# A change to a kernel

A Trainium2 kernel in raw Bass. Each change is traced through the code before it is run; then its result is given, and at the end why.

## The inputs

From the reference program:

~~~python
D_MODEL = 2048
BATCH = 1
SEQ = 256
DEPTH = 1
MIX_WIDTH = D_MODEL
RWKV_WIDTH = MIX_WIDTH // 2
RWKV_HEAD = 64
RWKV_HEADS = RWKV_WIDTH // RWKV_HEAD
DECAY_LORA = 64
AAA_LORA = 64
GATE_LORA = 160
RWKV_LN_EPS = 64e-5
ATT_WIDTH = MIX_WIDTH - RWKV_WIDTH
ATT_HEAD = 128
ATT_HEADS = ATT_WIDTH // ATT_HEAD
ATT_KV_HEADS = 2
IDX_HEADS = 16
IDX_HEAD = 64
TOPK_MAX = 256
Q_BLOCK = 128
ROPE_THETA = 500000.0
N_MEM = 256
CROSS_HEADS = 4
CROSS_HEAD = 128
D_FF = 4 * D_MODEL
NORM_EPS = 1e-5
RWKV_SPLITS = (RWKV_WIDTH, RWKV_WIDTH, RWKV_WIDTH, DECAY_LORA, AAA_LORA, GATE_LORA)
ATT_SPLITS = (ATT_WIDTH, ATT_KV_HEADS * ATT_HEAD, ATT_KV_HEADS * ATT_HEAD,
              IDX_HEADS * IDX_HEAD, IDX_HEAD, IDX_HEADS)
RWKV_COLS = sum(RWKV_SPLITS)
ATT_COLS = sum(ATT_SPLITS)
IN_COLS = RWKV_COLS + ATT_COLS
GRID_W = 64
CTX_LEN = 256
N_MIXERS = 3
N_MOD = 6
EPS = 1e-6
NEG_INF = -1e30
D_FF_2 = 5632
FFN_CONV = 3
CHUNK = 128
A_WIDTH = 2 * D_MODEL
A_GROUPS = 16
NA_HEADS = 16
def setup_inputs(seed=0):
    out = dict(first_inputs(seed))
    for name, value in second_inputs(seed + 1).items():
        if name != "x":
            out[name + "_2"] = value
    return out
def setup_inputs(seed=0):
    import zlib
    import numpy as np
    out = dict(_drawn_inputs(seed))
    spreads = {}
    factors = {'a0': 3.11,
     'k_k': 3.615,
     'lnx_w': 5.928,
     'lnx_b': 6.297,
     'norm_cross': 8.0,
     'norm_mem': 8.0,
     'norm_mlp': 7.546,
     'ffn_conv_b_2': 5.219}
    for name, (base, spread) in spreads.items():
        noise = np.random.default_rng([zlib.crc32(name.encode()), seed]).standard_normal(out[name].shape)
        drawn = base * np.exp(spread * noise) if base else spread * noise
        out[name] = jnp.asarray(drawn.astype(out[name].dtype))
    for name, factor in factors.items():
        out[name] = (out[name] * factor).astype(out[name].dtype)
    return out
~~~

## The kernel

This version passes the check below. Parts that the changes do not touch are left out, as marked.

~~~python
from contextlib import ExitStack
import numpy as np
import concourse.bass as bass
from concourse import mybir
F32 = mybir.dt.float32
F32R = mybir.dt.float32r
I32 = mybir.dt.int32
U8 = mybir.dt.uint8
ALU = mybir.AluOpType
ACT = mybir.ActivationFunctionType
AX_X = mybir.AxisListType.X
P = 128
T = 256
D = 2048
DC = D // P
RW = 1024
RWT = RW // P
CH = 64
FF2 = 5632
FF2C = FF2 // P
AWC = 4096 // P
RING = 4
SLOT = 1024
EPS_1 = 1e-5
EPS_2 = 1e-6
EPS_HEAD = 64e-5
THETA = 500000.0
ATT_SCALE = 128 ** -0.5
IDX_SCALE = 16 ** -0.5 * 64 ** -0.5
ADA_MLP = 128
ADA_UO = 64
ADA_V = 32
COL = {}
_n = 0
for _name, _w in [("spare", 24), ("norm_mix", DC), ("norm_cross", DC), ("norm_mem", DC), ("norm_mlp", DC), ("norm_final", DC),
                  ("norm_g0", DC), ("norm_g1", DC), ("final_g", DC), ("c", DC), ("ada_b", 96), ("g_v", AWC),
                  ("conv", FF2C * 8), ("mu", 27), ("w0", RWT), ("a0", RWT), ("k_k", RWT), ("k_a", RWT),
                  ("r_k", RWT), ("lnx_w", RWT), ("lnx_b", RWT), ("inv_freq", 2), ("i64", CH),
                  ("omu", 27)]:
    COL[_name] = _n
    _n += _w
NPAR = _n
NT = 48
# ... lines 44 to 49 stand in the diff
class Steps:
    def __init__(self, sems, names):
        self.sems, self.names, self.next = sems, names.split(), [0] * len(sems)
    def wait(self, eng, g, i, name):
        eng.wait_ge(self.sems[g], len(self.names) * i + self.names.index(name) + 1)
    def done(self, ins, g, name):
        assert self.names[self.next[g]] == name, (self.names[self.next[g]], name)
        self.next[g] = (self.next[g] + 1) % len(self.names)
        ins.then_inc(self.sems[g], 1)
def make_mixers(nc, at, sem, A, K, e):
    proj, par, col, one, ps, ident, act_in = (e[x] for x in "proj par col one ps ident act_in".split())
    apart, preload = e["apart"], e["preload"]
    O1, O2, O3 = e["O_HI"], e["O_ACT"] + 16 * K, e["O_KV"]
    lanes = range(2)
    def lane(name, shape, off, stride):
        return [at(f"{name}{g}", shape, off + g * stride) for g in lanes]
    OR, OA, OT0 = e["O_RAW"], e["O_ADA"], e["O_ACT"] + 4 * K
    OS = O2 + 11 * K + 640
    lwa0 = at("lwa0", [P, 2, 4, P], e["O_ACT"])
    lwa1 = at("lwa1", [P, 6, 4, P], OR)
    lwa = lambda n, k: lwa0[:, n, k, :] if n < 2 else lwa1[:, n - 2, k, :]
    def sets(name, shape, off, first):
        return [at(f"{name}{q}", shape, first[q] if q < 2 else OR + 12 * K + 9 * K * (q - 2) + off) for q in range(4)]
    ar = sets("ar", [P, 2, T], 0, (OA, OA + 2 * K))
    bk = sets("bk", [P, 2, T], 2 * K, (OA + 4 * K, OA + 6 * K))
    gg = sets("gg", [P, T], 5 * K, (O3 + 5 * K + 512, OS))
    bo = sets("bo", [P, T], 6 * K, (OS + K, OS + 2 * K))
    e1 = sets("e1", [P, 4, CH + 1], 7 * K, (O3 + 6 * K + 512, OS + 3 * K))
    rk = sets("rk", [P, 8], 7 * K + 1088, (e["O_HL"] + 9 * K + 768, e["O_HL"] + 9 * K + 800))
    W = 9 * K
    OP = OR + 36 * K
    def temps(name, shape, early, early_stride, late, late_stride):
        first, rest = lane(name + "_", shape, early, early_stride), lane(name, shape, late, late_stride)
        return [first, rest, rest, rest]
    tb = temps("tb", [P, 2, T], OT0, 6 * K, OP, W)
    kk = temps("kk", [P, T], OT0 + 2 * K, 6 * K, OP + 2 * K, W)
    aa = temps("aa", [P, T], OT0 + 3 * K, 6 * K, OP + 3 * K, W)
    sg = temps("sg", [P, T], OT0 + 4 * K, 6 * K, OP + 4 * K, W)
    cs = temps("cs", [P, T], OT0 + 5 * K, 6 * K, OP + 5 * K, W)
    am = temps("am", [P, T], O2, 4 * K, OP + 6 * K, W)
    kq = temps("kq", [P, T], O2 + K, 4 * K, OP + 7 * K, W)
    bp = temps("bp", [P, T], O2 + 2 * K, 4 * K, OP + 8 * K, W)
# ... lines 92 to 165 left out
    def sync(sp):
        for g in lanes:
            sp.wait_ge(YD.sems[g], RWKV_ALL)
# ... lines 169 to 187 left out
    def early_swaps(sp, stream):
        stream(0, 16)
        sp.wait_ge(rt_zero, 3)
        sp.wait_ge(e["evac_done"], 8 + 4)
        for a in (0, CH):
            sp.dma_start(kd[a:a + CH, 0, :], proj[0:CH, T_KI, 1:TW]).then_inc(kd_in, 16)
            for to, fr in ((0, 8), (8, 0)):
                sp.dma_start(kd[a + to:a + to + 8, 1, :], proj[fr:fr + 8, T_KI, 1:TW]).then_inc(kd_in, 16)
        stream(16, 28)
        sp.wait_ge(e["evac_done"], 8 + 8)
        swap_rows(sp, "r0", T_QI)
        swap_rows(sp, "r1", T_QI + 2)
    def gpsimd(pool):
# ... lines 201 to 222 left out
        for q in range(4):
            link(pool.tensor_scalar(ang, tp[:, 2, :], col("inv_freq", q // 2), None, ALU.mult))
# ... lines 225 to 263 left out
    def spread_bank(i, g):
# ... lines 265 to 267 left out
    def squares_k_a(act, i):
        for g in lanes:
# ... lines 270 to 272 left out
            PA.done(act.activation(kq[i][g][:, :], tiles(n)[1], ACT.Square, scale=col("k_k", n)), g, "kq")
    def gate_a(act, i):
        for g in lanes:
            PT.wait(act, g, i, "g")
            PA.done(act.activation(gg[2 * (i % 2) + g][:, :], bank(i, g, "g")[:, T:2 * T], ACT.Copy), g, "gg")
# ... lines 278 to 282 left out
    def sigmoids_a(act, i):
        for g in lanes:
            n = 2 * i + g
            PT.wait(act, g, i, "wa")
            PA.done(act.activation(sg[i][g][:, :], bank(i, 0, "wa")[:, g * T:(g + 1) * T], ACT.Sigmoid, bias=col("w0", n)), g, "sg")
            PA.done(act.activation(aa[i][g][:, :], bank(i, 1, "wa")[:, g * T:(g + 1) * T], ACT.Sigmoid, bias=col("a0", n)), g, "aa")
    def key_gain_a(act, i):
        for g in lanes:
            n = 2 * i + g
            PA.wait(act, g, i, "aa")
            PA.done(act.activation(am[i][g][:, :], aa[i][g][:, :], ACT.Identity, scale=col("k_a", n), bias=omka[:, n:n + 1]),
                    g, "am")
    def decays_a(act, i):
        for g in lanes:
            q = 2 * (i % 2) + g
            PD.wait(act, g, i, "cs")
            PA.done(act.activation(e1[q][:, :, 1:CH + 1], chunks(cs[i][g][:, :]), ACT.Exp, scale=-C_HALF), g, "e1")
            PA.done(act.activation(e2[i][g][:, :], cs[i][g][:, :], ACT.Exp, scale=C_HALF), g, "e2")
    def turned_a(act, i):
        for g in lanes:
            PT.wait(act, g, i, "tr")
            PA.done(act.activation(aw[i][g][:, :, :, 0:CH], by_head(bank(i, g, "tr")[:, 0:T]), ACT.Copy), g, "ta")
            PA.done(act.activation(tm[i][g][:, 0, :, :], bank(i, g, "tr")[:, T:2 * T].rearrange("p (a b) -> p a b", a=2),
                                   ACT.Copy), g, "tb")
            PA.done(act.activation(tm[i][g][:, 1:3, :, :], bank(i, g, "tv").rearrange("p (a b c) -> p a b c", a=2, b=2),
                                   ACT.Copy), g, "tc")
    def scalar(act, split_first):
# ... lines 310 to 312 left out
        def unit(i):
            for g in lanes:
                CA.done(act.activation(xx[g][:, :, :, :].rearrange("p a b c -> p (a b) c"),
                                       i64.unsqueeze(1).to_broadcast([P, 8, CH]), ACT.Copy), g, "ey")
        def applied_v(i):
            for g in lanes:
                CT.wait(act, g, i, "w")
                CA.done(act.activation(aw[i][g][:, :, :, CH:P], ps[:, 4 * g + 2, 0:T].rearrange("p (h b f) -> p h b f", h=2, b=2),
                                       ACT.Copy), g, "zw")
        def product(i, lv):
            for g in lanes:
                CT.wait(act, g, i, f"p{lv}")
                CA.done(act.activation(pp[g][:, :, :], ps[:, 4 * g, 0:T].rearrange("p (a b) -> p a b", a=4), ACT.Copy),
                        g, f"c{lv}")
        def applied(i):
            for g in lanes:
                CT.wait(act, g, i, "au")
                CA.done(act.activation(pa[g][:, :, :, :], ps[:, 4 * g, :].rearrange("p (a b c) -> p a b c", a=2, b=2),
                                       ACT.Copy), g, "ac")
            for g in lanes:
                CD.wait(act, g, i, "r2")
                CA.done(act.activation(swap(y1[g][:, :]), ps[:, 4 * g + 1:4 * g + 3, P:T].rearrange("p c (b t) -> p c b t", b=2),
                                       ACT.Copy), g, "y1")
# ... lines 336 to 342 left out
        def high(i):
            for g in lanes:
                for z in lanes:
                    YD.wait(act, z, i, "yg")
                YA.done(act.activation(act_in[:, 2 * i + g, 0:T], yq[g][:, :], ACT.Copy), g, "hi")
# ... lines 348 to 389 left out
        def turned_copy(k):
# ... lines 391 to 393 left out
            HA.done(act.activation(pt[k % 2][:, :, :], ps[:, 4 * (k % 2) + 1, 0:384].rearrange("p (a b) -> p a b", a=3),
                                   ACT.Copy), 0, f"pc{k}")
        def head(k):
            HT.wait(act, 0, 0, f"o{k}")
            HA.done(act.activation(act_in[:, 8 + k, 0:T], ps[:, 4 * (k % 2), 0:T], ACT.Copy), 0, f"h{k}")
# ... lines 399 to 402 left out
        for g in lanes:
            act.wait_ge(YD.sems[g], RWKV_ALL)
# ... lines 405 to 414 left out
    def index_scalar(act, n):
# ... lines 416 to 429 left out
        if n == 70:
            ID.wait(act, 0, 0, "k0q")
            act.wait_ge(e["sh_done"], MIXED.index(T_K + 1) + 1)
# ... lines 433 to 445 left out
        if n == 63:
            IT.wait(act, 0, 0, "vt")
            IA.done(act.activation(proj[:, T_VA:T_VA + 2, 1:TW], ps[:, 1, :].rearrange("p (a b) -> p a b", a=2), ACT.Copy),
# ... lines 449 to 452 left out
    def index_vector(dve, n):
# ... lines 454 to 499 left out
        if n == 72:
            dve.wait_ge(mk_in, 32)
            dve.tensor_scalar(omka, col("k_a", 0, RWT), -1.0, 1.0, ALU.mult, ALU.add).then_inc(pre_d, 1)
# ... lines 503 to 513 left out
        if n == 88:
            dve.wait_ge(e["sh_done"], MIXED.index(T_R + 1) + 1)
            bonus_d(dve, 0)
        if n == 94:
            dve.wait_ge(e["sh_done"], MIXED.index(T_V + 1) + 1)
# ... lines 519 to 633 left out
    def key_d(dve, i):
        for g in lanes:
            n = 2 * i + g
            PT.wait(dve, g, i, "rb")
            pd(dve, i, g, "kk", dve.scalar_tensor_tensor(kk[i][g][:, :], tiles(n)[1], col("k_k", n), bank(i, g, "rb")[:, 0:T],
# ... lines 639 to 643 left out
    def bonus_d(dve, i):
        for g in lanes:
# ... lines 646 to 648 left out
            pd(dve, i, g, "bp", dve.scalar_tensor_tensor(bp[i][g][:, :], tiles(n)[0], col("r_k", n), tb[i][g][:, 1, :],
# ... lines 650 to 671 left out
    def vector(dve, split_first):
# ... lines 673 to 745 left out
        def normed(i):
            for g in lanes:
# ... lines 748 to 750 left out
                yd_(i, g, "yn", dve.scalar_tensor_tensor(y, y, col("lnx_w", n), spread_bank(i, g), ALU.mult, ALU.mult), True)
                yd_(i, g, "yo", dve.scalar_tensor_tensor(y, y, col("lnx_b", n), bo[q][:, :], ALU.add, ALU.add), True)
# ... lines 753 to 894 left out
    def tensor(pe):
# ... lines 896 to 1026 left out
        def inverse(i):
            for g in lanes:
                YD.wait(pe, g, i, "vi")
                YT.done(spread(pe, spread_bank(i, g), rv[g][:, 4:8]), g, "vb")
# ... lines 1031 to 1113 left out
    return dict(sync=sync, early_swaps=early_swaps, gpsimd=gpsimd, scalar=scalar, vector=vector, tensor=tensor, loads=loads,
                late_loads=late_loads, lora_act=lora_act, index_scalar=index_scalar,
                index_vector=index_vector, index_tensor=index_tensor, lo=HD.sems[0], lo_all=len(HD.names))
def schedule(loop, iters, lens, split, evac, primed=0, ahead=None, aside=None, tail_first=False, early=None, first=None):
    S, R = sum(lens), RING + 1
# ... lines 1119 to 1173 left out
        self.n0, self.g0, self.lens, self.iters, self.S = n0, g0, lens, iters, sum(lens)
# ... lines 1175 to 1184 left out
def build(nc, A, out):
# ... lines 1186 to 1188 left out
    def sems(names):
        return [sem(x) for x in names.split()]
# ... lines 1191 to 1200 left out
    O_RAW, O_HI, O_LO, O_XN, O_ACT, O_P = 16 * K, 32 * K, 48 * K, 64 * K, 96 * K, 128 * K
# ... lines 1202 to 1204 left out
    O_TMP = O_PAR + (NPAR * 4 + 31) // 32 * 32
    h = at("h", [P, DC, T], 0)
# ... lines 1207 to 1209 left out
    xn = at("xn", [P, DC, 2 * T], O_XN, F32R)
    act_in = at("act_in", [P, DC, 2 * T], O_ACT, F32R)
# ... lines 1212 to 1218 left out
    rstd = at("rstd", [P, T], O_TMP + 9 * K)
    ident = at("ident", [P, P], O_TMP + 10 * K)
    ones = at("ones", [P, P], O_TMP + 10 * K + 512)
    mod = at("mod", [P, 96 + 2 * DC], O_TMP + 11 * K)
    zero = at("zero", [P, 1], O_TMP + 11 * K + 576)
    gq = at("gq", [P, 2, DC], O_TMP + 11 * K + 608)
    memx = at("memx", [P, DC, T], O_KV)
# ... lines 1226 to 1238 left out
    vtk = at("vtk", [P, AWC // 2, 2, T], O_P)
    vmix = at("vmix", [P, AWC, T], O_P)
    wst = at("wst", [P, 16, P], O_ACT + 24 * K)
    wsr = [at("wsr0", [P, 16, P], O_KV), at("wsr1", [P, 16, P], O_ADA)]
    bsb = at("bsb", [P, 16, P], O_P + 40 * K, end=O_KV)
    ssq = at("ssq", [P, 2, 8], O_TMP + 11 * K + 736)
    scr = at("scr", [P, 16], O_TMP + 11 * K + 800)
    nfg = at("nfg", [P, DC], O_TMP + 11 * K + 928)
    nt = at("nt", [P, 8, 2], O_TMP + 11 * K + 864)
    avs = at("avs", [P, 8, 2], O_PAR + 4 * (COL["spare"]))
    zc = at("zc", [P, 4, T + 2], O_P)
    yc = at("yc", [P, 4, T], O_P + 8 * K)
    fin = at("fin", [P, DC, T], O_P + 16 * K)
    ps = ctx.enter_context(nc.psum_tensor("ps", [P, 8, 512], F32))
    def col(name, j=0, n=1):
        c = COL[name] + j
        return par[:, bass.ds(c, n)] if not isinstance(c, int) else par[:, c:c + n]
    def one(x):
        return x.rearrange("p a c -> p (a c)")
    L, n, g = {}, 0, 0
    for name, it, lens in [("w_in", 6, [8, 8]), ("mix_out", 1, [8] * 4), ("kv", 1, [8, 8]), ("q", 1, [8]),
                           ("o", 1, [2] * 4), ("mlp", 4, [8] * 8), ("a_v", 4, [8, 8]), ("a_uo", 2, [8] * 8),
                           ("ffn", 2, [8] * 12), ("ffn_tail", 1, [8] * 6 + [6] * 4)]:
        L[name] = Lin(n, g, lens, it)
        n += it * sum(lens)
        g += it * len(lens)
    NSLOT = n
    MEM_AT, CROSS_AT = 14, 9
    AHEAD = {"mix_out": "kv", "kv": "q", "q": "o", "o": "mlp", "mlp": "a_v", "a_v": "a_uo", "a_uo": "ffn",
             "ffn": "ffn_tail"}
    FED = ("w_in", "mlp", "a_v", "ffn")
    primed = lambda nm: 2 * RING if nm in FED else RING if nm in AHEAD.values() else int(nm == "mix_out")
    LATE = ("q", "o", "mlp", "a_uo")
    THEN = {"o": "mlp", "mlp": "a_v", "a_uo": "ffn"}
    TAIL_FIRST = ("q", "o", "mlp", "a_uo")
    w_landed = [sem(f"w_landed{r}") for r in range(RING)]
    x_in = [sem(f"x_in{q}") for q in range(4)]
    ada_landed = [sem(f"ada_landed{r}") for r in range(4)]
    hi_done, lo_done, slot_used, tile_done, hl_done, evac_done = sems(
        "hi_done lo_done slot_used tile_done hl_done evac_done")
    ada_sum, mod_done, c_in, c_done, gq_done, r_kept = sems("ada_sum mod_done c_in c_done gq_done r_kept")
    par_in, const_in, mem_in, mix_in, out_in = sems("par_in const_in mem_in mix_in out_in")
    sq_done, ss_done, stat_done, rt_done, rs_done, rstd_done = sems(
# ... lines 1282 to 1288 stand in the diff
    y_done, y_sum, s_done, pads = sems("y_done y_sum s_done pads")
    NORM = {nm: k for k, nm in enumerate(["mix", "mem", "cross", "mlp", "final", "g0", "g1", "out"])}
    SQ, k = {}, 0
    for nm, c in [("mix", 16), ("mem", 16), ("cross", 16), ("mlp", 16), ("final", 28), ("g1", 16),
                  ("out", 16)]:
        SQ[nm] = (k, k + c)
        k += c
    XP = {nm: 16 * k for k, nm in enumerate(["mix", "mem", "cross", "mlp", "g0", "g1"])}
    HS = {"mix_out": (0, "cross"), "mlp": (16, "final"), "a_uo": (80, "g1"),
          "ffn": (112, "out"), "ffn_tail": (144, "out")}
    SQ_AT = {"mix_out": SQ["cross"][0], "o": SQ["mlp"][0], "mlp": SQ["final"][0], "a_uo": SQ["g1"][0],
             "ffn": SQ["out"][0], "ffn_tail": SQ["out"][0]}
    stat_bank = {nm: L[ph].bank(0, 0) for nm, ph in [("mix", "w_in"),
                                                     ("mlp", "mlp"), ("final", "a_v"), ("g0", "a_v"),
                                                     ("g1", "ffn")]}
    stat_bank["mem"], stat_bank["cross"] = L["mix_out"].bank(0, 1), L["kv"].bank(1, 0)
    stat_bank["out"] = L["ffn_tail"].bank(10, 0)
    SPREADS = ["mix", "mlp", "g0", "g1", "out"]
    spread_bank = {nm: 4 - 4 * (stat_bank[nm] // 4) + 1 for nm in SPREADS}
    stat_bank["mlp"] = L["mlp"].bank(1, 0)
    spread_bank["mlp"] = stat_bank["mlp"] + 2
    RS = {}
    def sums_h(nm, i):
        return nm != "ffn" and isinstance(i, int) and i == L[nm].iters - 1
    AI = {"mlp": 0, "a_uo": 64, "ffn": 96, "ffn_tail": 128}
    loaded = []
    def preload(act, func):
        k = len(loaded)
        loaded.append(func)
        act.activation(scr[:, k:k + 1], zero[:, :], func)
    def apart(eng):
        eng.nop(nofuse=True)
    mixer = make_mixers(nc, at, sem, A, K, dict(O_HI=O_HI, O_ACT=O_ACT, O_KV=O_KV, proj=proj, par=par,
                                                col=col, one=one, ps=ps, ident=ident, act_in=act_in,
                                                evac_done=evac_done, apart=apart, preload=preload, memx=memx, mem_in=mem_in, par_in=par_in,
                                                O_HL=O_TMP, O_RAW=O_RAW, O_ADA=O_ADA, xn_ready=xn_ready, sh_done=sh_done,
                                                p_done=8 + 4 * 12))
    norm_after = {"mlp": L["mlp"].g0, "final": L["a_v"].g0,
                  "g0": L["a_v"].g0, "g1": L["ffn"].g0, "out": L["ffn_tail"].g0 + 10}
    FT = {"ffn": 0, "ffn_tail": 64}
    FC = {"ffn": 0, "ffn_tail": 32}
    def tile_wait(eng, lin, i, g, t):
        if t < 3:
# ... lines 1332 to 1338 left out
    def cross_scalar(act, split):
        split(0, 0)
        preload(act, ACT.Exp)
        for k in range(6):
# ... lines 1343 to 1347 left out
            if 1 <= k <= 4:
# ... lines 1349 to 1352 left out
                XA.done(act.activation(pxt[:, q % 2, :, :], ps[:, 4 + q % 2, :].rearrange("p (a b) -> p a b", a=4),
                                       ACT.Copy), 0, f"pc{q}")
            if k == 4:
                split(0, 1)
            if k >= 2:
                q = k - 2
                XT.wait(act, 0, 0, f"o{q}")
                XA.done(act.activation(act_in[:, q, 0:T], ps[:, 6 + q % 2, 0:T], ACT.Copy), 0, f"h{q}")
# ... lines 1361 to 1415 left out
    v_summed, v_root, v_scaled, w_scaled, mixed, shaped = sems("v_summed v_root v_scaled w_scaled mixed shaped")
# ... lines 1417 to 1420 left out
    def rstd_scalar(act):
        preload(act, ACT.Sqrt)
        act.wait_ge(v_summed, 2)
        act.activation(avs[:, 2, :], avs[:, 1, :], ACT.Sqrt, scale=-2.0).then_inc(v_root, 1)
        act.wait_ge(v_summed, 6)
        act.wait_ge(mix_in, 32)
        for k in range(4):
            w = slice(4 * k, 4 * k + 4)
            act.activation(wsr[0][:, w, :], wst[:, w, :], ACT.Copy, scale=avs[:, 3, 0:1]).then_inc(w_scaled, 1)
# ... lines 1430 to 1448 left out
    def shape(dve, k):
        for gr in range(4 * k, 4 * k + 4):
            dve.wait_ge(mixed, gr + 1)
            for q in range(2):
                dve.scalar_tensor_tensor(
                    vmix[:, 2 * gr + q, :].rearrange("p (n t) -> p n t", n=2),
                    ps[:, mix_bank(k) + gr % 4, q * T:(q + 1) * T].rearrange("p (n t) -> p n t", n=2),
                    col("g_v", 2 * gr + q), bsb[:, gr:gr + 1, :].to_broadcast([P, 2, P]), ALU.mult, ALU.add)\
                   .then_inc(shaped, 1)
    def mixing(pe, g, s):
# ... lines 1459 to 1462 left out
        k = MIX_AT.index((g, s))
# ... lines 1464 to 1469 left out
                    ins = pe.matmul(ps[:, mix_bank(k) + gr % 4, (2 * q + c) * P:(2 * q + c + 1) * P],
                                    vtk[:, gr, c, q * P:(q + 1) * P], wsr[c][:, gr, :], start=True, stop=True)
            ins.then_inc(mixed, 1)
    block = ctx.enter_context(nc.Block())
    @block.sync
    def _(sp):
        for q in range(4):
            sp.dma_start(h[:, 4 * q:4 * q + 4, :], A["xT"][:, 4 * q:4 * q + 4, :]).then_inc(x_in[q], 16)
        def load(n, r):
            sp.wait_ge(lo_done, n + 1)
            sp.dma_start(raw[:, r, :], A["stream"][bass.ds(n, 1), :, :].rearrange("a p c -> (a p) c"))\
              .then_inc(w_landed[r], 16)
        def load_ada(m, r):
            sp.wait_ge(ada_sum, m + 1)
            sp.dma_start(ada_land[r], A["ada"][bass.ds(m, 1), :, :].rearrange("a p c -> (a p) c"))\
              .then_inc(ada_landed[r], 16)
        def stream(n0, n1):
            with sp.Fori(0, (n1 - n0) // 4) as q:
                for r in range(4):
                    load(n0 + 4 * q + r, r)
        first = L["mix_out"].n0
        mixer["early_swaps"](sp, stream)
        stream(28, first)
        mixer["sync"](sp)
        for r in range(RING):
            load(first + r, r)
        sp.wait_ge(mixer["lo"], mixer["lo_all"])
        def stream_with_ada(n0, m0, count):
            with sp.Fori(0, (count - 4) // 4) as q:
                for r in range(8):
                    if r % 2 == 0:
                        load_ada(m0 + 4 * q + r // 2, r // 2)
                    load(n0 + 4 + 8 * q + r, r % 4)
            for r in range(4):
                load_ada(m0 + count - 4 + r, r)
                load(n0 + 2 * count - 4 + r, r)
        mlp, a_v, uo = L["mlp"], L["a_v"], L["a_uo"]
        stream(first + 4, mlp.n0 + 4)
        stream_with_ada(mlp.n0, 0, ADA_MLP)
        stream(a_v.n0, a_v.n0 + 4)
        stream_with_ada(a_v.n0, ADA_MLP, ADA_V)
        stream(uo.n0, uo.n0 + 68)
# ... lines 1512 to 1520 stand in the diff
        pool.memset(proj[:, :, 0:1], 0.0).then_inc(cols_zero, 1)
        pool.memset(zero[:, :], 0.0).then_inc(cols_zero, 1)
        pool.memset(ones[:, :], 1.0).then_inc(cols_zero, 1)
        def sum_squares(nm):
            n0 = SQ[nm][0]
            if NORM[nm] > 0 and nm != "mem":
                pool.wait_ge(stat_done, 1 if nm == "cross" else NORM[nm])
            if nm == "mem":
                pool.wait_ge(stat_done, 1)
                pool.sem_inc(ss_done, 1)
            for m in range(n0, SQ[nm][1] - (0 if nm in ("mem", "cross") else 4)):
                q, two = m - n0, nm == "final"
                pool.wait_ge(sq_done, m + 1)
                if m:
                    pool.wait_ge(ss_done, m)
                acc, new, first = (ssm, sqm[:, q % 4, :], q == 0) if nm == "mem" else (ss, tt[:, q % 4, :], q == 0)
                if two:
                    acc, new, first = (sg, tg[:, q // 2 % 4, :], q == 1) if q % 2 else (ss, tt[:, q // 2 % 4, :], q == 0)
                if first:
                    pool.tensor_copy(acc[:, :], new).then_inc(ss_done, 1)
                else:
                    pool.tensor_tensor(acc[:, :], acc[:, :], new, ALU.add).then_inc(ss_done, 1)
        mixer["gpsimd"](pool)
        pool.memset(gq[:, 0, :], 1.0).then_inc(gq_done, 1)
        pool.tensor_tensor(gq[:, 1, :], col("norm_final", 0, DC), col("norm_final", 0, DC), ALU.mult).then_inc(gq_done, 1)
        sum_squares("mem")
# ... lines 1547 to 1552 stand in the diff
        act.dma_start(ident[:, :], A["const"][:, C_ID, :]).then_inc(const_in, 16)
        mixer["loads"](act)
        loop = looped(act)
        def split(lin):
            def f(i, p):
                r = p % RING
                act.wait_ge(w_landed[r], 16 * (lin.n0 // 4 + i * (lin.S // 4) + p // 4 + 1))
                act.wait_ge(slot_used, lin.slot(i, p) + 1)
                act.activation(whi[:, r, :], raw[:, r, :], ACT.Copy).then_inc(hi_done, 1)
            return f
        def half(lin, i, g, t):
            tile_wait(act, lin, i, g, t)
            act.wait_ge(evac_done, lin.tile(i, g, t) + 5)
            act.activation(hl[:, t, :], ps[:, lin.bank(g, t), T:2 * T], ACT.Copy).then_inc(hl_done, 1)
        def squares(src, dst, n0, chunks=range(DC)):
            for j in chunks:
                if j >= 4:
                    act.wait_ge(ss_done, n0 + j - 3)
                act.activation(dst[:, j % 4, :], src[:, j, :], ACT.Square).then_inc(sq_done, 1)
        def norm(nm):
            n = 2 if nm == "final" else 1
            y, x = (nx[:, 1, :], nx[:, 0, :]) if nm in ("mem", "cross") else (nt[:, 2:2 + n, :], nt[:, 0:n, :])
            act.wait_ge(rt_done, NORM[nm] + n)
            act.activation(y, x, ACT.Sqrt, scale=-2.0).then_inc(rs_done, n)
        def prepare(nm, shift=None, chunks=range(DC), ahead=None):
            dst, x = act_in if nm == "cross" else xn, sqm if nm == "mem" else tt
            for j in chunks:
                if ahead and j in range(3, 14, 2) and (nm == "mix" or j > 4):
                    ahead(0, (j + 1) // 2)
                act.wait_ge(xp_done, XP[nm] + j + 1)
                b = zero[:, :] if shift is None else mod[:, shift + j:shift + j + 1]
                act.activation(dst[:, j, 0:T], x[:, j % 4, :], ACT.Identity, bias=b).then_inc(xh_done, 1)
        def residual(nm, i, down):
            def f(g):
                def q(t):
                    if not sums_h(nm, i):
                        return
                    j = 4 * (g - down) + t
                    act.wait_ge(h_sum, HS[nm][0] + 16 * i + j + 1)
                    act.activation(tt[:, t, :], h[:, j, :], ACT.Square).then_inc(sq_done, 1)
                    if nm == "mlp" and j < 12:
                        if j >= 4:
                            act.wait_ge(ss_done, SQ_AT[nm] + 2 * (j - 4) + 2)
                        act.activation(tg[:, t, :], h[:, j, :], ACT.Square, scale=col("norm_final", j)).then_inc(sq_done, 1)
# ... lines 1597 to 1602 left out
        def high(nm, i, m):
            act.wait_ge(r_done, AI[nm] + 16 * i + m + 1)
            act.activation(act_in[:, m, 0:T], tt[:, m % 4, :], ACT.Copy).then_inc(ah_done, 1)
# ... lines 1606 to 1610 left out
        act.wait_ge(cols_zero, 2)
# ... lines 1612 to 1620 left out
        def w_in(lin, i, g, t):
            def before(t):
                j = 8 * i + 4 * g + t
                if j in MIXED:
                    c = MIXED.index(j)
# ... lines 1626 to 1628 left out
                    act.activation(tt[:, c % 4, :], proj[:, j, 0:T], ACT.Identity, bias=zero[:, :], scale=col("mu", mu_of(j)))\
                       .then_inc(mb_done, 1)
            staged(t, lambda t: half(lin, i, g, t), before)
        def index(i, p):
            n = 16 * i + p
            if n == 20:
                mixer["lora_act"](act)
            if n == 60:
                mixer["late_loads"](act)
            mixer["index_scalar"](act, n)
        run("w_in", w_in, index)
# ... lines 1640 to 1642 left out
        def mem_norm(i, p):
# ... lines 1644 to 1647 left out
            if MEM_AT + 1 < p <= MEM_AT + 1 + DC:
# ... lines 1649 to 1652 left out
        def cross_norm(i, p):
            if p == CROSS_AT:
                norm("cross")
            if CROSS_AT + 1 < p <= CROSS_AT + 1 + DC // 2:
                prepare("cross", None, range(2 * (p - CROSS_AT - 2), 2 * (p - CROSS_AT - 1)))
        def values(lin, b):
# ... lines 1659 to 1664 left out
            act.activation(vx[:, :, b, :], ps[:, lin.bank(1, 2 * b), :].rearrange("p (a c) -> p a c", a=4), ACT.Copy)\
# ... lines 1666 to 1675 left out
        def gained(i, p):
# ... lines 1677 to 1680 left out
            j0 = 4 * (5, 6, 8, 10).index(p)
            for j in range(j0, j0 + 4):
                act.wait_ge(evac_done, L["o"].tile(0, j // 4, j % 4) + 9)
                act.activation(xn[:, j, 0:T], h[:, j, :], ACT.Identity, bias=zero[:, :], scale=col("norm_mlp", j)).then_inc(xh_done, 1)
# ... lines 1685 to 1710 left out
                act.wait_ge(slot_used, lin.slot(i, lin.ends[g]) + RING)
            v = vtk[:, 2 * o:2 * o + 2, b, :]
            act.activation(v, ps[:, lin.bank(g, 2 * b), :].rearrange("p (a c) -> p a c", a=2), ACT.Gelu_apprx_tanh)\
               .then_inc(evac_done, 2)
            act.wait_ge(evac_done, lin.tile(i, g, 2 * b + 1) + 9)
            act.activation(tt[:, 2 * b:2 * b + 2, :], v, ACT.Square, accum_out=ssq[:, b, o:o + 1]).then_inc(v_done, 1)
        run("a_v", a_v)
        act.sem_inc(hl_done, 32)
        rstd_scalar(act)
        def a_uo(lin, i, g, t):
            def gelu(t):
                act.wait_ge(evac_done, lin.tile(i, g, t) + 9)
                act.activation(tt[:, t, :], tt[:, t, :], ACT.Gelu_apprx_tanh).then_inc(g_done, 1)
            if g < 4:
                staged(t, lambda t: half(lin, i, g, t), gelu, lambda t: high("a_uo", i, 4 * g + t))
            else:
                staged(t, lambda t: half(lin, i, g, t), residual("a_uo", i, 4)(g))
        run("a_uo", a_uo)
        norm("g1")
        prepare("g1", 48, ahead=split(L["ffn"]))
        def ffn(nm, up):
            def f(lin, i, g, t):
                if g >= up:
                    return staged(t, lambda t: half(lin, i, g, t), residual(nm, i, up)(g))
                k4 = FT[nm] + 4 * (len(lin.lens) - 4) * i + 4 * g
                def middle(t):
                    act.wait_ge(evac_done, lin.tile(i, g, t) + 9)
                    apart(act)
                    a = FC[nm] + 16 * i + 2 * g + t % 2
                    c = COL["conv"] + 8 * a + 4 * (t // 2)
                    w = lambda q: par[:, c + q:c + q + 1] if isinstance(c, int) else par[:, bass.ds(c + q, 1)]
                    act.activation(yc[:, t, :], zc[:, t, 1:T + 1], ACT.Identity, bias=w(3), scale=w(1))\
                       .then_inc(y_done, 1)
                def gate(t):
                    if t < 2:
                        act.wait_ge(y_sum, 2 * (k4 + t) + 2)
                        act.activation(yc[:, t, :], yc[:, t, :], ACT.Silu).then_inc(s_done, 1)
                def hi(t):
                    if t >= 2:
                        high(nm, i, 2 * g + t - 2)
                staged(t, lambda t: half(lin, i, g, t), middle, gate, hi)
            return f
# ... lines 1753 to 1758 stand in the diff
        dve.sem_inc(evac_done, 8)
        dve.sem_inc(ada_sum, 4)
        links = [0]
        loop = looped(dve)
        def split(lin):
            def f(i, p):
                r = p % RING
                n = lin.slot(i, p)
                dve.wait_ge(hi_done, n + 1)
                dve.tensor_tensor(wlo[:, r, :], raw[:, r, :], whi[:, r, :].bitcast(F32), ALU.subtract)\
                   .then_inc(lo_done, 1)
            return f
        def sum_ada(n):
            q, half, r = n // 2, n % 2, n % 4
            dve.wait_ge(ada_landed[r], 16 * (n // 4) + 16)
            if half:
                dve.wait_ge(ada_sum, n + 4)
            dve.tensor_tensor_reduce(ada_land[r], ada_land[r], cbc[:, half, :], 1.0,
                                     mod[:, q:q + 1] if half else col("ada_b", q), ALU.mult, ALU.add, mod[:, q:q + 1])\
               .then_inc(ada_sum, 1)
        def sum_two_slots_on(n0):
            def f(i, p):
                if p % 2 and p < 67:
                    if p == 5:
                        sum_ada(n0 + 32 * i)
                    sum_ada(n0 + 32 * i + (p - 3) // 2)
            return f
        def add(lin, i, g, t, dst):
            dve.wait_ge(hl_done, lin.tile(i, g, t) + 1)
            dve.tensor_tensor(dst, ps[:, lin.bank(g, t), 0:T], hl[:, t, :], ALU.add).then_inc(evac_done, 1)
        def norm(nm, eps, eps_then=None):
            n = 1 if eps_then is None else 2
            dve.wait_ge(stat_done, NORM[nm] + n)
            b = stat_bank[nm]
            if nm in norm_after:
                dve.wait_ge(evac_done, 8 + 4 * norm_after[nm])
            wide = nm in ("mem", "cross")
            half_x, root, y, sq = ((nx[:, 0, :], nx[:, 1, :], rstd[:, :], nx[:, 1, :]) if wide else
                                   (nt[:, k:k + n, :] for k in range(0, 8, 2)))
            def link(ins):
                ins.then_inc(rstd_done, 1)
                links[0] += 1
# ... lines 1801 to 1816 left out
        def scale_of(nm):
            return ps[:, spread_bank[nm], 0:T]
        def prepare(nm, src, gain, shift=None, chunks=range(DC), ahead=None):
# ... lines 1820 to 1825 left out
            for j in chunks:
                r = rstd[:, :] if nm in ("mem", "cross") else scale_of(nm)
                if j == 0 and nm in SPREADS:
                    dve.wait_ge(spread_done, SPREADS.index(nm) + 1)
                if nm == "g0" and j == 4:
                    dve.tensor_copy(rstd[:, :], ps[:, spread_bank[nm], T:2 * T]).then_inc(h_normed, 1)
                    dve.wait_ge(h_normed, 1)
# ... lines 1833 to 1840 left out
            if j == DC - 1:
                low(j)
        def residual(nm, i, down, gate=None):
            def f(g):
                def q(t):
# ... lines 1846 to 1859 left out
                    ins.then_inc(h_sum, 1)
# ... lines 1861 to 1876 left out
        prepare("mix", h, lambda j: col("norm_mix", j), ahead=split(L["w_in"]))
        dve.wait_ge(cols_zero, 2)
        dve.tensor_scalar(col("omu", 0, 27), col("mu", 0, 27), -1.0, 1.0, ALU.mult, ALU.add).then_inc(omu_done, 1)
        dve.wait_ge(omu_done, 1)
        def w_in(lin, i, g, t):
            def mix(t):
                j = 8 * i + 4 * g + t
                if j in MIXED:
                    dve.wait_ge(mb_done, MIXED.index(j) + 1)
                    x = proj[:, j, 1:TW]
                    dve.scalar_tensor_tensor(x, x, col("omu", mu_of(j)), tt[:, MIXED.index(j) % 4, :], ALU.mult, ALU.add)\
# ... lines 1888 to 1893 left out
        def mem_norm(i, p):
            if p == MEM_AT:
                norm("mem", EPS_1)
            if MEM_AT < p <= MEM_AT + DC:
                prepare("mem", memx, lambda j: col("norm_mem", j), None, [p - MEM_AT - 1])
        run("mix_out", lambda lin, i, g, t: residual("mix_out", i, 0)(g)(t), mem_norm)
        def cross_norm(i, p):
            if p == CROSS_AT:
                norm("cross", EPS_1)
            if CROSS_AT < p <= CROSS_AT + DC // 2:
                prepare("cross", h, lambda j: col("norm_cross", j), None,
# ... lines 1905 to 1913 left out
        def gained(i, p):
# ... lines 1915 to 1918 left out
            j0 = 4 * (6, 7, 9, 11).index(p)
            for j in range(j0, j0 + 4):
                dve.wait_ge(xh_done, XP["mlp"] + j + 1)
                dve.scalar_tensor_tensor(xn[:, j, T:2 * T], h[:, j, :], col("norm_mlp", j), xn[:, j, 0:T].bitcast(F32),
# ... lines 1923 to 1927 left out
        def mlp(lin, i, g, t):
            def up(t):
# ... lines 1930 to 1933 left out
                dve.scalar_tensor_tensor(tt[:, t, :], tt[:, t, :], 0.0, rstd[:, :], ALU.max, ALU.mult)\
# ... lines 1935 to 1940 left out
        def beside_mlp(i, p):
            if (i, p) == (0, 8):
                norm("mlp", EPS_1)
            if (i, p) == (0, 9):
                dve.wait_ge(spread_done, SPREADS.index("mlp") + 1)
                dve.tensor_copy(rstd[:, :], scale_of("mlp")).then_inc(r_kept, 1)
# ... lines 1947 to 1949 left out
        def modulation(n, gain, nm):
            dve.wait_ge(ada_sum, 4 + n)
            dst = 96 if nm == "g0" else 96 + DC
            k = 1 if nm == "g0" else 3
            dve.scalar_tensor_tensor(mod[:, dst:dst + DC], mod[:, gain:gain + DC], 1.0, col("norm_" + nm, 0, DC),
# ... lines 1955 to 1957 left out
        dve.tensor_tensor(nfg[:, :], mod[:, 96:96 + DC], col("norm_final", 0, DC), ALU.mult).then_inc(mod_done, 1)
# ... lines 1959 to 1961 left out
        def final_norm(i, p):
            if p % 2:
                sum_ada(ADA_MLP + 8 * i + (p - 5) // 2)
            elif i < 2:
                j = 8 * i + (p - 6) // 2
                dve.scalar_tensor_tensor(h[:, j, :], h[:, j, :], col("norm_final", j), rstd[:, :], ALU.mult, ALU.mult)\
                   .then_inc(h_normed, 1)
        run("a_v", lambda lin, i, g, t: None, final_norm)
        dve.wait_ge(h_normed, 1 + DC)
# ... lines 1971 to 1983 left out
            else:
                residual("a_uo", i, 4, 32)(g)(t)
        def beside(i, p):
            for k, (g, s) in enumerate(MIX_AT):
                if (i, p) == (0, 8 * g + s + 4):
                    shape(dve, k)
        run("a_uo", a_uo, beside, lambda i, p: sum_two_slots_on(ADA_MLP)(i, p) if i == 1 else None)
        modulation(ADA_MLP + 2 * ADA_V, 64, "g1")
        norm("g1", EPS_2)
        prepare("g1", h, lambda j: mod[:, 96 + DC + j:97 + DC + j], 48, ahead=split(L["ffn"]))
        dve.memset(zc[:, :, 0:1], 0.0).then_inc(pads, 1)
        dve.memset(zc[:, :, T + 1:T + 2], 0.0).then_inc(pads, 1)
        dve.wait_ge(pads, 2)
        def ffn(nm, up):
            def f(lin, i, g, t):
                if g >= up:
                    return residual(nm, i, up, 80)(g)(t)
                k4 = FT[nm] + 4 * (len(lin.lens) - 4) * i + 4 * g
                def z(t):
                    add(lin, i, g, t, zc[:, t, 1:T + 1])
                def taps(t):
                    a = FC[nm] + 16 * i + 2 * g + t % 2
                    c = COL["conv"] + 8 * a + 4 * (t // 2)
                    w = lambda q: par[:, c + q:c + q + 1] if isinstance(c, int) else par[:, bass.ds(c + q, 1)]
                    dve.wait_ge(y_done, k4 + t + 1)
                    dve.scalar_tensor_tensor(yc[:, t, :], zc[:, t, 0:T], w(0), yc[:, t, :], ALU.mult, ALU.add)\
                       .then_inc(y_sum, 1)
                    dve.wait_ge(y_sum, 2 * (k4 + t) + 1)
                    dve.scalar_tensor_tensor(yc[:, t, :], zc[:, t, 2:T + 2], w(2), yc[:, t, :], ALU.mult, ALU.add)\
                       .then_inc(y_sum, 1)
                def product(t):
                    if t >= 2:
                        m = 2 * g + t - 2
                        dve.wait_ge(ss_done, SQ_AT[nm])
                        dve.wait_ge(s_done, (2 * (len(lin.lens) - 4) * i + FT[nm] // 2) + 2 * g + t - 1)
                        dve.wait_ge(y_sum, 2 * (k4 + t) + 2)
                        dve.tensor_tensor(tt[:, m % 4, :], yc[:, t - 2, :], yc[:, t, :], ALU.mult).then_inc(r_done, 1)
                def lo(t):
                    if t >= 2:
                        low(nm, i, 2 * g + t - 2)
                staged(t, z, taps, product, lo)
            return f
# ... lines 2026 to 2032 stand in the diff
               .then_inc(fin_done, 1)
    @block.tensor
    def _(pe):
        pe.sem_inc(slot_used, RING)
        def group(lin, i, g, x, ready, aside=None):
            p0, n = lin.ends[g] - lin.lens[g], lin.lens[g]
            def wide(s, c, t, stop=False):
                return pe.matmul(ps[:, lin.bank(g, t), :], whi[:, (p0 + s) % RING, c * 512 + t * P:c * 512 + (t + 1) * P],
                                 x[:, 2 * s + c, :], start=s + c == 0, stop=stop)
            def narrow(s, c, t):
                return pe.matmul(ps[:, lin.bank(g, t), 0:T], wlo[:, (p0 + s) % RING, c * 512 + t * P:c * 512 + (t + 1) * P],
                                 x[:, 2 * s + c, 0:T], start=False, stop=False)
            def narrows(s):
                pe.wait_ge(lo_done, lin.slot(i, p0 + s) + 1 + RING)
                for c in range(2):
                    for t in range(4):
                        ins = narrow(s, c, t)
                ins.then_inc(slot_used, 1)
            for s in range(n - 1):
                if aside:
                    aside(g, s)
                pe.wait_ge(hi_done, lin.slot(i, p0 + s) + 1)
                for c in range(2):
                    if ready:
                        pe.wait_ge(ready[0], ready[1] + 2 * s + c + 1)
                    for t in range(4):
                        if s + c == 0:
                            pe.wait_ge(evac_done, lin.tile(i, g, t) + 1)
                        wide(s, c, t)
                if lin is not L["w_in"]:
                    if s % 2:
                        narrows(s - 1)
                        narrows(s)
                    elif s == n - 2:
                        narrows(s)
                else:
                    narrows(s)
            s = n - 1
            if aside:
                aside(g, s)
            pe.wait_ge(lo_done, lin.slot(i, p0 + s) + 1 + RING)
            if ready:
                pe.wait_ge(ready[0], ready[1] + 2 * n)
            for t in range(4):
                narrow(s, 0, t)
# ... lines 2078 to 2130 left out
        def stat(nm, after=None):
# ... lines 2132 to 2159 left out
        def spread(nm):
            b = spread_bank[nm]
# ... lines 2162 to 2166 left out
            ins.then_inc(spread_done, 1)
        pe.wait_ge(cols_zero, 3)
        for _ in range(20):
            pe.matmul(ps[:, stat_bank["mix"] + 2, 0:P], ones[:, :], ones[:, :], start=True, stop=True)
        for j in range(DC):
            pe.wait_ge(sq_done, j + 1)
            for c in range(2):
                ins = pe.matmul(ps[:, stat_bank["mix"] + c, 0:1], tt[:, j % 4, c * P:(c + 1) * P], ones[:, 0:1],
                                start=j == 0, stop=j == DC - 1)
            ins.then_inc(stat_done if j == DC - 1 else ss_done, 1)
# ... lines 2177 to 2236 left out
        run("ffn_tail", lambda g: xn if g < 6 else act_in,
            lambda i, g: {6: (ai_ready, AI["ffn_tail"])}.get(g))
        stat("out", L["ffn_tail"].g0 + 10)
# ... lines 2240 to 2255 left out
def _arrays(x):
# ... lines 2257 to 2295 left out
    put("final_g", _chunks(f["final_g_2"]))
# ... lines 2297 to 2338 left out
    feat = lambda v: np.ascontiguousarray(v.T.reshape(DC, P, T).transpose(1, 0, 2))
# ... lines 2340 to 2345 left out
def kernel(**inputs):
# ... lines 2347 to 2352 left out
    out = nc.dram_tensor("out", (P, DC, T), F32, kind="ExternalOutput").ap()
# ... lines 2354 to 2357 left out
~~~

## The check

Each version is built for the chip and then run in the instruction-level simulator with its race detector on. The run must end, and the outputs must be finite and agree with the reference within bounds. A version can fail by a data race, a semaphore race, a deadlock, NaN or inf, wrong values, a read of memory that it has not written, or a refusal by the build. The simulator fills memory that was never written with NaN and refuses most reads of bytes that still belong to an earlier tile. The race detector takes semaphore waits and drains, with what follows from them, as order. Queue order serves between TensorE's matmuls and transposes, except in the row-tile case below; on another engine it does not order a compute instruction's write after an earlier compute instruction's read, whatever the distance. It also counts as data races, when nothing orders them, two engines on one PSUM bank and 32-partition quadrant, reads included; two matmuls from different row tiles of one tiling mode into one bank and quadrant; and two Pool instructions in which different Q7 cores both read or both write the same 16 partitions, the cores being counted from each operand's start partition. A wait on an engine's compute instruction covers its earlier compute instructions. Most reads of SBUF or PSUM bytes last written under another tensor's name are refused, padding included.

## Change 1, to the kernel above

~~~diff
--- before.py
+++ after.py
@@ -44,6 +44,7 @@
 T_LORA, T_KI, T_QI, T_Q, T_KA, T_VA, T_K, T_R, T_V = 0, 3, 4, 12, 20, 22, 24, 32, 40
 MU_OF = {T_R: 0, T_K: 8, T_V: 16, T_LORA: 24}
 MIXED = [0, 1, 2] + list(range(T_K, NT))
+FIN = 11
 C_HALF = float(np.exp(-0.5))
 TW = T + 1
 C_ID, C_ONES, C_BLK1, C_BLK64, C_ROPE, C_ROPEI, C_DUP, C_DUPR = range(8)
@@ -1282,7 +1283,7 @@
         "sq_done ss_done stat_done rt_done rs_done rstd_done")
     rs2_done, spread_done, xp_done, xh_done, xn_ready = sems("rs2_done spread_done xp_done xh_done xn_ready")
     h_sum, r_done, ah_done, ai_ready, g_done, v_done = sems("h_sum r_done ah_done ai_ready g_done v_done")
-    cols_zero, h_normed, fin_done = sems("cols_zero h_normed fin_done")
+    cols_zero, h_normed, fin_done, fin_gained, fin_scaled, fin_rstd = sems("cols_zero h_normed fin_done fin_gained fin_scaled fin_rstd")
     x_t, x_a, x_d = sems("x_t x_a x_d")
     mb_done, sh_done, omu_done = sems("mb_done sh_done omu_done")
     m_t, m_a, m_d = sems("m_t m_a m_d")
@@ -1512,9 +1513,11 @@
         sp.wait_ge(mixed, 16)
         stream_with_ada(uo.n0 + 64, ADA_MLP + ADA_V, ADA_V)
         stream(L["ffn"].n0, NSLOT)
-        for q in range(4):
-            sp.wait_ge(fin_done, 4 * q + 4)
-            sp.dma_start(out[:, 4 * q:4 * q + 4, :], fin[:, 4 * q:4 * q + 4, :]).then_inc(out_in, 16)
+        for a, b in ((0, 4), (4, 8), (8, FIN)):
+            sp.wait_ge(fin_done, b)
+            sp.dma_start(out[:, a:b, :], fin[:, a:b, :]).then_inc(out_in, 16)
+        sp.wait_ge(fin_scaled, DC - FIN)
+        sp.dma_start(out[:, FIN:DC, :], fin[:, FIN:DC, :]).then_inc(out_in, 16)
         sp.wait_ge(out_in, 64)
     @block.gpsimd
     def _(pool):
@@ -1547,6 +1550,10 @@
         sum_squares("cross")
         for nm in ("mlp", "final", "g1", "out"):
             sum_squares(nm)
+        pool.wait_ge(fin_rstd, 1)
+        for j in range(FIN, DC):
+            pool.wait_ge(fin_gained, j - FIN + 1)
+            pool.tensor_tensor(fin[:, j, :], fin[:, j, :], rstd[:, :], ALU.mult).then_inc(fin_scaled, 1)
     @block.scalar
     def _(act):
         act.dma_start(par[:, :], A["par"]).then_inc(par_in, 16)
@@ -1753,6 +1760,11 @@
         run("ffn", ffn("ffn", 8))
         run("ffn_tail", ffn("ffn_tail", 6))
         norm("out")
+        for j in range(FIN, DC):
+            act.wait_ge(h_sum, HS["ffn_tail"][0] + j + 1)
+            act.activation(fin[:, j, :], h[:, j, :], ACT.Copy, scale=col("final_g", j)).then_inc(fin_gained, 1)
+        act.wait_ge(spread_done, SPREADS.index("out") + 1)
+        act.activation(rstd[:, :], ps[:, spread_bank["out"], 0:T], ACT.Copy).then_inc(fin_rstd, 1)
     @block.vector
     def _(dve):
         dve.sem_inc(lo_done, RING)
@@ -2026,7 +2038,7 @@
         run("ffn", ffn("ffn", 8))
         run("ffn_tail", ffn("ffn_tail", 6))
         norm("out", EPS_2)
-        for j in range(DC):
+        for j in range(FIN):
             if j == 0:
                 dve.wait_ge(spread_done, SPREADS.index("out") + 1)
             dve.scalar_tensor_tensor(fin[:, j, :], h[:, j, :], col("final_g", j), scale_of("out"), ALU.mult, ALU.mult)\
~~~

### Trace

1. The diff, hunk by hunk.
 - Constants: `FIN = 11`, the split point of the 16 output chunks.
 - Semaphores: `fin_gained`, `fin_scaled` and `fin_rstd` are added.
 - Sync: the output leaves in DMAs over chunks 0-3, 4-7, 8-10 (on `fin_done`) and 11-15 (on `fin_scaled`).
 - GpSimd: after `sum_squares("out")`, five in-place multiplies of `fin[:, j, :]` by `rstd[:, :]`.
 - ScalarE: after `norm("out")`, five gained copies of `h` into `fin`, then a copy of `ps[:, spread_bank["out"], 0:T]` into `rstd`.
 - VectorE: the last loop shrinks from 16 to 11 trips; each trip still reads `scale_of("out")`.

2. Sync counts. VectorE gives one `fin_done` per trip, 11 in all. The waits are `b` = 4, 8 and 11, so the last is met exactly. `fin_scaled` gets one per GpSimd trip, j = 11..15, five in all, and the wait is `DC - FIN` = 16 - 11 = 5. Four DMAs add 16 each to `out_in`, which reaches 64. Chunks 0-10 and 11-15 cover 16 with no overlap. These counts close.

3. GpSimd waits. `pool.wait_ge(fin_rstd, 1)` is met by the single ScalarE copy. Trip j = 11 waits `fin_gained` >= 1, j = 13 waits 3, j = 15 waits 5; ScalarE raises it five times in that order. Each multiply takes two SBUF operands and writes SBUF, so the bar on PSUM for GpSimd is respected. The inputs and the output cover the same 128 partitions, so each Q7 core stays on its own 16, and chunks differ from trip to trip. Each semaphore has one incrementing engine, so a wait has only one set of increments to be met by. Nothing is left open here.

4. ScalarE gained copies. Is `h[:, j, :]` final when read? `HS["ffn_tail"][0]` is 144, so j = 11 waits `h_sum` >= 156 and j = 15 waits 160. The residual of `ffn_tail` counts chunk j as 144 + j + 1 (`HS[nm][0] + 16 * i + j + 1` with i = 0), the same numbers, so the read follows the VectorE add. `col("final_g", j)` has an integer j and names the parameter columns that the old VectorE loop read. ACT.Copy with a per-partition scale is already used with `scale=avs[:, 3, 0:1]`.

5. Who else holds the bytes of `fin`? It starts at `O_P + 16 * K` and takes 16 chunks of 1 KiB. `zc` is 4 * 258 * 4 = 4128 bytes from `O_P`; `yc` runs from 8 K to 12 K. Neither reaches 16 K. `vmix` covers these bytes, but it belongs to `a_uo`; the `h_sum` total of 156 comes from VectorE well after its last use there. Each byte GpSimd reads in `fin` was written under that name by ScalarE in step 4's copies.

6. The `rstd` buffer. Its printed earlier writers are VectorE copies for "mlp" and "g0" and the wide norms, with reads in `mlp` and `final_norm`. ScalarE writes it after `spread_done` for "out", which follows VectorE's `norm("out")` links through TensorE. A wait on a later VectorE instruction covers its earlier ones, so those reads are behind the write. GpSimd reads `rstd` after `fin_rstd`, so the new write precedes the new reads.

7. Could anything hang? ScalarE first finishes `norm("out")`, whose square root VectorE needs for the statistic. The gained copies then wait only on `h_sum`, which VectorE has already raised before its own norm. The `spread_done` wait depends on TensorE and VectorE, neither of which waits on `fin_gained` or `fin_rstd`. GpSimd's new waits come after all its sums. No cycle shows.

8. The PSUM access. `spread_bank["out"]` is `4 - 4 * (stat_bank["out"] // 4) + 1`, hence bank 1 or bank 5. ScalarE does:
 `act.wait_ge(spread_done, SPREADS.index("out") + 1)`, then `act.activation(rstd[:, :], ps[:, spread_bank["out"], 0:T], ACT.Copy)`.
 `SPREADS` has five names and "out" is index 4, so the wait is for 5. VectorE does:
 `dve.wait_ge(spread_done, SPREADS.index("out") + 1)` at j = 0, also for 5, then `dve.scalar_tensor_tensor(fin[:, j, :], h[:, j, :], col("final_g", j), scale_of("out"), ...)`.
 `scale_of` returns `ps[:, spread_bank[nm], 0:T]`: the same bank, columns 0 to 255, all 128 partitions, hence all four quadrants.

9. Is one of the two reads ordered behind the other? VectorE's 11 trips carry no wait after j = 0, and none names `fin_rstd` or `fin_gained`. ScalarE's copy has no wait on `fin_done`. Its earlier `h_sum` waits concern VectorE instructions before `norm("out")`, so they order nothing against the final loop. Both engines are released by the same fifth increment of `spread_done`. At j = 0, at j = 5 and at j = 10 the VectorE read of the bank is unordered with the ScalarE read. Both being reads does not help: the Trainium skill's PSUM page says that ScalarE and VectorE reading one bank and quadrant together raise `PSUM_COLLISION`, reads against reads included, and that colliding reads mostly return wrong data. The check counts exactly this pair as a data race.

10. Does the shorter ScalarE path remove the overlap in time? ScalarE's five gained copies can finish while VectorE runs the norm and TensorE the spread, so the copy would start with VectorE's first trip. Even when ScalarE is late, no semaphore separates it from the 11 trips; the detector takes only waits and drains as order, so timing would not clear it.

11. Weighing. Counts, operands, `fin`, `rstd` and the wait graph close. The shared-bank read is unordered on every schedule and stands at the first contact of the two engines after `spread_done` reaches 5. The forecast is a data race in the form of a PSUM bank conflict between the ScalarE copy of the spread and the VectorE final loop.

Verdict before the run: it fails with a data race (chance of passing: 4 in 100).

### Result

The version failed with a data race.

~~~text
PsumBankConflict: PSUM bank conflict (core 0): Activation READ(ps) and the earlier DVE READ(ps) both use PSUM bank 1, partitions 0-31, and nothing orders them: the earlier instruction is DVE instruction #3113 and engine Activation is only synchronized with DVE instructions through #3102.
Prior Instruction I-13318 : DVE TensorScalarPtr out=[dt.float32@fin_94_set+2560:[[4096, 128], [1, 256]]] in=[dt.float32@h_49_set+2560:[[4096, 128], [1, 256]], dt.float32@par_58_set+146:[[824, 128], [1, 1]], dt.float32@ps_set+512:[[4096, 128], [1, 256]]] op0=AluOpType.mult reverse0=False op1=AluOpType.mult reverse1=False apply_transpose=False is_tensor_scalar_addr=False is_scalar_tensor_tensor=True is_tensor_tensor_scan=False negate_second_output=False  update:S[fin_done]++1
Current Instruction I-7134 : ACT Activation wait:S[spread_done]>=5 out=[dt.float32@rstd_62_set:[[256, 128], [1, 256]]] in=[dt.float32@ps_set+512:[[4096, 128], [1, 256]], 0, 1, 0] func=ActivationFunctionType.Copy  update:S[fin_rstd]++1
~~~

## Trying a fix

Step 9 found it: DVE #3113 reads bank 1 for `fin`, while Activation, released by `spread_done` >= 5, is synchronized only through #3102. The added ScalarE copy needs an order against all 11 trips; a `fin_rstd` wait before the first supplies it without holding GpSimd behind them.

~~~diff
--- before.py
+++ after.py
@@ -2042,4 +2042,5 @@
             if j == 0:
                 dve.wait_ge(spread_done, SPREADS.index("out") + 1)
+                dve.wait_ge(fin_rstd, 1)
             dve.scalar_tensor_tensor(fin[:, j, :], h[:, j, :], col("final_g", j), scale_of("out"), ALU.mult, ALU.mult)\
                .then_inc(fin_done, 1)
~~~

The single increment of `fin_rstd` completes the ScalarE read before any of VectorE's 11 bank reads. ScalarE reaches it after `h_sum` 160 and `spread_done` 5, neither of which needs the final loop, so no cycle appears. GpSimd waits for the same count, which stays 1. The remaining risk is a second race on `fin` or `rstd` against an unprinted user, hidden by the first message; the printed orders make that unlikely. Chance of passing: 90 in 100.

The patched version passed the check.

The pass confirms that the `fin_rstd` wait orders ScalarE's read before VectorE's 11 and that no second fault shows in the simulator; the patched version was not run on a chip. The patch cures the fault and keeps every part of the change. It gives up the overlap of the copy with VectorE's trips, which now also follow the five gained copies. A ScalarE wait for `fin_done` of 11 before the copy would order the pair too, but hold GpSimd back.

## Why change 1 failed

Two engines may not use one PSUM bank and quadrant unordered, reads included. The rule is in the check and in the Trainium skill's PSUM page, which measures a ScalarE read with a VectorE read raising `PSUM_COLLISION` with mostly wrong data. A chip would be harmed wherever the reads overlap; that is not run for this kernel. In the first kernel only VectorE's final loop read the spread here, so no second reader needed an order.

The trace in hindsight. Steps 8 and 9 decided it: the same slice, one shared increment of `spread_done`, and no wait between the readers.

Step 8 left bank 1 or 5 open, and the message settles it as bank 1. Step 9 named j = 10 among the unordered trips, which is the one reported.

The patched version keeps the GpSimd multiplies, the five gained copies, the ScalarE copy and the split DMAs, so the closings in steps 2 to 6 are borne out in the simulator. Step 7's graph gains one edge, VectorE's final loop behind `fin_rstd`, and the run ends without a deadlock. Part of step 6 rests on left-out lines of the norms.

To carry over. When work is split so that a second engine also reads or writes a PSUM bank in the same quadrant, look for the waits that order the two engines, directly or through a third; a common wait on the producer orders neither against the other.
